# A change to a kernel

A Trainium2 kernel in raw Bass. Each change is traced through the code before it is run; then its result is given, and at the end why.

## The inputs

From the reference program:

~~~python
D_MODEL = 1024
BATCH = 1
SEQ = 512
DEPTH = 2
BLOCK = 128
EPS = 1e-6
HEAD_DIM = 64
SB_HEADS = 8
SW_HEADS = 8
SW_KV_HEADS = 2
SW_GROUP = SW_HEADS // SW_KV_HEADS
WINDOW = 128
SB_WIDTH = SB_HEADS * HEAD_DIM
SW_Q_WIDTH = SW_HEADS * HEAD_DIM
SW_KV_WIDTH = SW_KV_HEADS * HEAD_DIM
EVEN_SPLITS = [SB_WIDTH, SB_WIDTH, SB_WIDTH, SW_Q_WIDTH, SW_KV_WIDTH, SW_KV_WIDTH]
EVEN_IN_WIDTH = sum(EVEN_SPLITS)
EVEN_OUT_WIDTH = SB_WIDTH + SW_Q_WIDTH
REL_BUCKETS = 32
REL_MAX_DIST = 128
MLA_HEADS = 16
MLA_NOPE_DIM = 64
MLA_ROPE_DIM = 32
MLA_V_DIM = 64
MLA_Q_RANK = 384
MLA_KV_RANK = 256
MLA_DOWN_WIDTH = MLA_Q_RANK + MLA_KV_RANK + MLA_ROPE_DIM
ROPE_THETA = 10000.0
FFN_HIDDEN = -(-8 * D_MODEL // (3 * 256)) * 256
N_EVEN = (DEPTH + 1) // 2
N_ODD = DEPTH // 2
F32 = jnp.float32
DEPTH_2 = 1
MIX_DIM = D_MODEL
RWKV_HEADS = 8
RWKV_HEAD_DIM = 64
RWKV_DIM = RWKV_HEADS * RWKV_HEAD_DIM
LORA_W = 64
LORA_A = 64
LORA_G = 128
DIFF_HEADS = 4
DIFF_HEAD_DIM = 64
Q_BLOCK = 128
def setup_inputs(seed=0):
    out = dict(first_inputs(seed))
    for name, value in second_inputs(seed + 1).items():
        if name != "x":
            out[name + "_2"] = value
    return out
def setup_inputs(seed=0):
    import zlib
    import numpy as np
    out = dict(_drawn_inputs(seed))
    spreads = {}
    factors = {'even_sinks': 2.958,
     'mla_q_norm': 8.0,
     'mla_kv_norm': 7.014,
     'k_k_2': 8.0,
     'ln_x_b_2': 5.959,
     'lambda_q1_2': 4.301,
     'lambda_k1_2': 4.157,
     'lambda_q2_2': 5.789,
     'conv_b_2': 3.486}
    for name, (base, spread) in spreads.items():
        noise = np.random.default_rng([zlib.crc32(name.encode()), seed]).standard_normal(out[name].shape)
        drawn = base * np.exp(spread * noise) if base else spread * noise
        out[name] = __import__('jax').numpy.asarray(drawn.astype(out[name].dtype))
    for name, factor in factors.items():
        out[name] = (out[name] * factor).astype(out[name].dtype)
    return out
~~~

## The kernel

This version passes the check below. Parts that the changes do not touch are left out, as marked.

~~~python
from contextlib import ExitStack
import math
import numpy as np
import concourse.bass as bass
from concourse import mybir
F32 = mybir.dt.float32
F32R = mybir.dt.float32r
BF16 = mybir.dt.bfloat16
I32 = mybir.dt.int32
ACT = mybir.ActivationFunctionType
ALU = mybir.AluOpType
AX = mybir.AxisListType
P = 128
SEQ = 512
D = 1024
KT = D // P
ST = SEQ // P
# ... lines 18 to 30 left out
def constants():
    q = np.arange(P)[:, None]
    k = np.arange(P)[None, :]
    cols = []
# ... lines 35 to 130 left out
NORMS = [("even", 8), ("ffn0", 8), ("mla", 8), ("q", 3), ("kv", 2), ("ffn1", 8), ("pre", 8), ("post", 8), ("fpre", 8)]
# ... lines 132 to 137 left out
def build(nc, d, out, scratch, stages):
    units, first = units_of(stages, d)
    NU = len(units)
    norm_use, sq_base, split_base, n_sq, n_split = {}, {}, {}, 0, 0
# ... lines 142 to 155 left out
    with ExitStack() as ctx:
# ... lines 157 to 160 left out
        bank = [ctx.enter_context(nc.psum_tensor(f"bank{i}", [P, 512], F32)) for i in range(8)]
        nconst = d["const_cols"].shape[1]
        con = sb("con", [P, nconst])
# ... lines 164 to 172 left out
        XH = sb("XH", [P, KT, SEQ], F32R)
# ... lines 174 to 207 left out
        setup_loaded = sem("setup_loaded")
# ... lines 209 to 213 left out
        turned = sem("turned")
        turned_out = sem("turned_out")
# ... lines 216 to 225 left out
        sq_ready = sem("sq_ready")
# ... lines 227 to 230 left out
        rstd_ready = sem("rstd_ready")
# ... lines 232 to 235 left out
        norm_hi = sem("norm_hi")
# ... lines 237 to 239 left out
        normed_out = sem("normed_out")
        scaled_out = sem("scaled_out")
# ... lines 242 to 254 left out
        down_ready = sem("down_ready")
# ... lines 256 to 358 left out
        vrow = region(3 * P, 3, P)
# ... lines 360 to 395 left out
        gain_row = arena[:, fin_at:fin_at + D]
        fin = arena[:, fin_at + D:fin_at + D + ST * D].rearrange("p (a n) -> p a n", n=D)
# ... lines 398 to 453 left out
        S = region(512, 2, 4, CH)
# ... lines 455 to 482 left out
        frstd = small[:, 86:90]
# ... lines 484 to 545 left out
        down_base = {s: KT * i for i, s in enumerate(ffn_order)}
# ... lines 547 to 551 left out
            return {"even": (turned_out, 1 + p + 1), "ffn0": (lin_free, out_tiles("even") + p + 1),
                    "mla": (down_added, down_base["ffn0"] + p + 1), "ffn1": (lin_free, out_tiles("mla") + p + 1),
                    "pre": (down_added, down_base["ffn1"] + p + 1), "post": (lin_free, out_tiles("mix2") + p + 1),
                    "fpre": (normed_out, p + 1)}[name]
# ... lines 556 to 558 left out
        def gain_of(name, k):
            return gain12[:, k:k + 1] if name == "pre" else V(GAIN[name][0], GAIN[name][1] + k)
# ... lines 561 to 576 left out
        def units_read():
# ... lines 578 to 580 left out
            for u, (stage, _) in enumerate(units):
# ... lines 582 to 585 left out
                elif stage.endswith("_down") and ffn_name in hid_base:
# ... lines 587 to 589 left out
                    else:
                        read.append((down_ready, down_base[ffn_name] + KT))
# ... lines 592 to 604 left out
        def latent_pair(pp):
# ... lines 606 to 608 left out
            return XH[:, slot, :], XL[:, slot, :]
        LATENT_OUT = (4, 5, 6, 7, 3, 0, 1, 2)
        SCORE = (0, 1, 2, 7)
        def banded_keys(n):
            pair, i = divmod(n, 4)
            tiles = min(i + 1, 2)
            return pair, i, tiles, slice(P * (i + 1 - tiles), P * (i + 1))
# ... lines 616 to 622 left out
        def chunk(n):
            return slice(n * CH, (n + 1) * CH)
        def base_of(h):
            return 64 * (h % 2)
        def side(h):
            return slice(CH * h, CH * (h + 1))
        def quarter(q):
            return slice(BL * q, BL * (q + 1))
# ... lines 631 to 634 left out
        def feature_blocks(x):
            return x.rearrange("p (a b) -> p a b", b=P)
        def token_major(half, t):
            return X[:, 4 * half:4 * half + 4, P * t:P * (t + 1)]
# ... lines 639 to 647 left out
        WSCORE = (4, 5, 6, 2)
        SBOFF = {0: 0, 1: 512, 3: 896, 2: 1024}
        SBANK = {0: (0, 0), 1: (1, 0), 3: (1, 384), 2: (2, 0)}
        SBSET = ((4, 5, 6), (0, 1, 2))
        SBPIECE = (((1, 512, 512), (2, 1024, 256)), ((0, 0, 512),))
        SBOUT = (7, 3)
        KVB = (3, 7)
# ... lines 655 to 662 stand in the diff
                sp.dma_start(dst, src).then_inc(w_loaded[slot], 16)
            def load_plain(u):
                if u >= 2:
                    sp.wait_ge(w_lo_ready, u - 1)
                load(u % 2, units[u][1])
            def by_block(i):
                return inv[i].rearrange("(n q) (r j) -> q r n j", q=4, j=BL)
            def inverse_blocks():
                sp.wait_ge(rw_ak, 4)
                for q in range(4):
                    sp.dma_start(by_block(0)[q], Ak[quarter(q), :, quarter(q % 2)]).then_inc(inv_out, 16)
                sp.wait_ge(inv_out, 64)
                sp.dma_start(Asub.rearrange("p a b -> p (a b)"), inv[0]).then_inc(inv_in, 16)
                sp.wait_ge(inv_solved, 1)
                sp.dma_start(inv[1], XTs.rearrange("p a b -> p (a b)")).then_inc(inv_in, 16)
                sp.wait_ge(inv_solved, 2)
                sp.dma_start(inv[2], Xs.rearrange("p a b -> p (a b)")).then_inc(inv_out, 16)
                sp.wait_ge(inv_in, 32)
                sp.wait_ge(rw_zero, 1)
                for q in range(4):
                    sp.dma_start(XTbd[0][quarter(q), :, quarter(q)], by_block(1)[q][:, 0:16, :]).then_inc(inv_back, 16)
                sp.wait_ge(inv_out, 80)
                for q in range(4):
                    sp.dma_start(Xc[quarter(q), :, :], by_block(2)[q]).then_inc(inv_back, 16)
                sp.wait_ge(rw_zero, 2)
                for q in range(4):
                    sp.dma_start(XTbd[1][quarter(q), :, quarter(q)], by_block(1)[q][:, 16:32, :]).then_inc(inv_late, 16)
            def load_x(f):
                sp.dma_start(xtok[:, :, P * f:P * (f + 1)],
                             d["x"][0].rearrange("(a p) n -> p a n", p=P)[:, :, P * f:P * (f + 1)])\
                    .then_inc(x_loaded[min(f, KT - 2)], 16)
            def half_unit(half):
                rows = slice(KT // 2 * half, KT // 2 * (half + 1))
                return w_raw[:, 0, 1024 * half:1024 * (half + 1)].rearrange("p (t n) -> p t n", n=256), units[0][1][:, rows, :]
            load_x(0)
            sp.dma_start(*half_unit(0)).then_inc(w_first, 16)
            for f in range(1, 4):
                load_x(f)
            sp.dma_start(*half_unit(1)).then_inc(w_loaded[0], 16)
# ... lines 702 to 704 left out
            sp.dma_start(con[:, 2 * P:nconst], d["const_cols"][:, 2 * P:nconst]).then_inc(consts_loaded, 16)
            u = 2
            while u < NU:
                stage = units[u][0]
                if stage.endswith("_up"):
# ... lines 710 to 712 left out
                    with sp.Fori(1, HT // 2) as i:
                        for c, w in enumerate((gate, up)):
                            sp.wait_ge(w_lo_ready, i * 2 + (u + c - 1))
                            load((u + c) % 2, w[:, bass.ds(i * 256, 256)].rearrange("(t p) n -> p t n", p=P))
                    u += HT
                elif stage.startswith("ffn"):
# ... lines 719 to 721 left out
                    with sp.Fori(1, 5) as i:
                        for c in range(2):
                            sp.wait_ge(w_lo_ready, i * 2 + (u + c - 1))
# ... lines 725 to 728 left out
                else:
                    if u == first["mix_out"]:
                        inverse_blocks()
                        sp.wait_ge(rw_al, 2)
                    if u == first["mix_out"] + 1:
                        sp.wait_ge(rw_t, NCH)
                    load_plain(u)
                    u += 1
# ... lines 737 to 744 stand in the diff
                    sp.dma_start(out[0][rows, cols], fin[:, t, cols]).then_inc(stored, 16)
            sp.wait_ge(stored, 16 * 2 * ST)
        @block.gpsimd
        def _(pool):
            links = [0]
            def link(ins):
# ... lines 751 to 753 left out
            def sum_squares(name):
                for k in range(tiles_of[name] - (name == "post")):
                    j = sq_base[name] + k
                    pool.wait_ge(sq_ready, j + 1)
# ... lines 758 to 762 left out
                    else:
                        pool.wait_ge(sq_used, summed(j))
                        pool.tensor_tensor(sq_acc, sq_acc, squares[:, j % 3, :], ALU.add).then_inc(sq_used, 1)
            pool.dma_start(sinks, d["even_sinks"].broadcast_to([P, 8])).then_inc(side_loaded, 16)
            pool.dma_start(tabx[0:32, :], d["rel_bias_table"]).then_inc(side_loaded, 16)
            pool.wait_ge(turned, 9)
            pool.wait_ge(sq_used, ST)
            for parity in range(2):
                rows = slice(64 - 64 * parity, 128 - 64 * parity)
# ... lines 772 to 786 left out
            for s in stages:
# ... lines 788 to 790 left out
                if s in ("ffn0", "ffn1"):
                    sum_squares(s)
                    if s == "ffn1":
                        pool.dma_start(lamv[:, 0:256], d["lambdas"].broadcast_to([P, 256])).then_inc(side_loaded, 16)
                if s == "ffn2":
                    sum_squares("post")
                    at = vcol["ln_ffn_post_2"]
# ... lines 798 to 805 stand in the diff
                if s == "mla":
                    sum_squares("mla")
                    sum_squares("q")
                    sum_squares("kv")
                if s == "mix2":
                    sum_squares("pre")
                    pool.wait_ge(down_added, down_base["ffn1"] + KT)
# ... lines 813 to 816 left out
                    pool.wait_ge(rstd_ready, norm_use["pre"] + 1)
# ... lines 818 to 876 left out
                    inner_rows(0, 1)
                    pool.wait_ge(rw_al, 1)
                    inner_rows(1, NCH)
                    pool.wait_ge(rw_al, 2)
                    for c in range(1, NCH):
                        bonus(c)
                        value_rows(c)
# ... lines 884 to 889 stand in the diff
                act.wait_ge(act_link, links[0])
            def exp_and_log():
                act.preload_act_table_set("natural_log_exp_and_others")
            def split(u):
                if u >= NU:
                    return
                act.wait_ge(w_loaded[u % 2], 16 * (u // 2 + 1))
                if u >= 2:
                    act.wait_ge(*read_of[u - 2])
                for to, frm in split_pieces(u, w_raw, w_hi):
                    last = act.activation(to, frm, ACT.Copy)
                last.then_inc(w_hi_ready, 1)
            def square(j, src, scale):
                if j >= 3:
                    act.wait_ge(sq_used, summed(j - 2))
                act.activation(squares[:, j % 3, :], src, ACT.Square, scale=scale).then_inc(sq_ready, 1)
# ... lines 906 to 909 left out
            def high(name, p):
                k = tile_at(name, p)
                act.wait_ge(*x_ready(name, p))
                act.activation(XH[:, k, :], X[:, k, :], ACT.Copy, scale=gain_of(name, k)).then_inc(norm_hi, 1)
            def feed(name):
                for p in range(KT):
                    high(name, p)
# ... lines 917 to 921 left out
            def up_split():
# ... lines 923 to 925 left out
                act.activation(w_hi[:, u % 2, :], w_raw[:, u % 2, :], ACT.Copy).then_inc(w_hi_ready, 1)
            def turned_kept(k):
                act.wait_ge(turned, 10 + k + 1)
                act.activation(X[:, k, :], bank[TURN_BANK[k]][:, :], ACT.Copy).then_inc(turned_out, 1)
            def own_split(u):
# ... lines 931 to 933 left out
                act.activation(own_hi, w_raw[:, u % 2, :], ACT.Copy).then_inc(w_hi_ready, 1)
            def reciprocal_root(name, to=rstd, eps=epsb[:, 0:1]):
                act.wait_ge(ss_ready, norm_use[name] + 1)
                link(act.activation(to, bank[7][:, :], ACT.Ln, bias=eps))
                act.activation(to, to, ACT.Exp, scale=-0.5).then_inc(rstd_ready, 1)
            def attention(name, between=lambda n: None):
                A = ATT[name]
                groups, g0, h0 = A["list"], A["g0"], A["h0"]
                def evacuate(n):
# ... lines 943 to 948 left out
                    act.activation(PTb[:, g % 2, lo:hi], bank[3 + g % 2][:, lo:hi], ACT.Copy).then_inc(at_pt, 1)
                for n, (h, gi, tiles) in enumerate(groups):
# ... lines 951 to 957 left out
                    for i, k0, nk, c in tiles:
                        last = act.activation(Pb[:, g % 3, c:c + P * nk], src[:, c:c + P * nk], ACT.Exp,
                                              bias=negm[:, hh % 2, i:i + 1],
                                              scale=A["scale"],
# ... lines 962 to 967 left out
            def latent_attention(half):
                A = ATT[f"mla{half}"]
                groups, g0 = A["list"], A["g0"]
                def evacuate(n):
# ... lines 972 to 977 left out
                    act.activation(PTm[:, g % 4, lo:hi], bank[3 + g % 2][:, lo:hi], ACT.Copy).then_inc(at_pt, 1)
                def pair_high(p):
                    act.wait_ge(at_o, g0 + 6 * p + 6)
                    pp = 4 * half + p
                    act.activation(latent_pair(pp)[0], bank[5 + pp % 2][:, :], ACT.Copy).then_inc(ot_hi, 1)
# ... lines 983 to 1000 left out
            def banded_attention():
                def evacuate(n):
# ... lines 1003 to 1006 left out
                    act.activation(PTw[:, n % 4, 0:2 * P * tiles], bank[n % 2][:, 0:2 * P * tiles],
                                   ACT.Copy).then_inc(wn_pt, 1)
                for n in range(16):
# ... lines 1010 to 1013 left out
                    for k in range(2):
                        last = act.activation(Pw[:, n % 4, k, lo:257], Sw[:, n % 2, k, lo:257], ACT.Exp, scale=-1.0,
# ... lines 1016 to 1027 left out
            def even_out_high(m):
                t, at = EVEN_OUT[m]
                act.wait_ge(wn_o, 8 if m < 2 else 16)
                act.activation(XH[:, 4 + t, :], bank[at][:, :], ACT.Copy).then_inc(ot_hi, 1)
            def ln_part(h, piece):
# ... lines 1033 to 1039 left out
                link(act.activation(part, part, ACT.Exp, scale=-1.0))
# ... lines 1041 to 1056 left out
            def out_pair(t):
# ... lines 1058 to 1060 left out
                act.activation(XH[:, t, :], bank[SBOUT[t % 2]][:, :], ACT.Copy).then_inc(sb_ohi, 1)
# ... lines 1062 to 1066 left out
                            highs(name, 0, 5)
                        mean_square(name, 2 * (u - first[stage]) + t)
                    if u == tok_units(stage)[-1]:
                        highs(name, 5, KT)
            def highs(name, k0, k1):
                for k in range(k0, k1):
                    if k < KT - 1:
# ... lines 1074 to 1080 stand in the diff
                    high("even", k)
                act.wait_ge(w_loaded[0], 16)
                act.activation(w_hi[:, 0, 1024:2048], w_raw[:, 0, 1024:2048], ACT.Copy).then_inc(w_hi_ready, 1)
                for k in range(4, KT):
                    high("even", k)
                qkv = tok_units("even_qkv")
                split(qkv[0] + 1)
                for f in range(KT - 1):
                    act.wait_ge(x_loaded[f], 16 if f < KT - 2 else 32)
                for t in range(ST):
                    act.activation(xtok[:, t, :], xtok[:, t, :], ACT.Square,
                                   scale=1.0 / 32, accum_out=xsq[:, t:t + 1]).then_inc(sq_ready, 1)
                reciprocal_root("even")
# ... lines 1094 to 1107 left out
            def ffn_hidden_split(s, u0, j):
                for c in range(2):
                    k = 2 * j + c
                    to = XH[:, k % 4, :] if j else early_hi[:, c, :]
                    act.activation(to, hid[:, k, :], ACT.Copy).then_inc(hs_hi, 1)
            def ffn(s):
                u0, h0 = first[s + "_up"], hid_base[s]
                if s == "ffn2":
                    feed("fpre")
                def up_high(i, last=False):
# ... lines 1118 to 1122 left out
                    act.activation(w_hi[:, (u0 + 1) % 2, :], w_raw[:, (u0 + 1) % 2, :], ACT.Copy).then_inc(w_hi_ready, 1)
                def body(i):
                    for c in range(2):
                        act.wait_ge(g_out, i * 2 + (h0 + c + 1))
                        if s != "ffn2":
# ... lines 1128 to 1130 left out
                        else:
                            act.wait_ge(hid_done, i * 2 + h0)
                            act.activation(cv[:, c, :], raw_u[:, c, :], ACT.Identity, scale=V3(i, c, 2, 0),
                                           bias=VB(i, c, 0)).then_inc(cv_act, 1)
                    if s == "ffn2" and isinstance(i, int) and i == 0:
                        up_high(1)
                    else:
                        act.wait_ge(w_loaded[u0 % 2], i * 16 + 16 * (u0 // 2 + 2))
                        act.wait_ge(g_ready, i * 2 + (h0 + 2))
                        act.activation(w_hi[:, u0 % 2, :], w_raw[:, u0 % 2, :], ACT.Copy).then_inc(w_hi_ready, 1)
                    if s == "ffn2":
                        for c in range(2):
                            act.wait_ge(u_out, i * 2 + (h0 + c + 1))
                            act.activation(cv[:, 2 + c, :], raw_u[:, 2 + c, :], ACT.Identity, scale=V3(i, c, 2, 1),
# ... lines 1145 to 1169 left out
                with act.Fori(0, 4) as i:
                    for c in range(2):
# ... lines 1172 to 1174 left out
                        act.activation(w_hi[:, slot, :], w_raw[:, slot, :], ACT.Copy).then_inc(w_hi_ready, 1)
                        for e in range(2):
                            act.activation(XH[:, 2 * c + e:2 * c + e + 1, :],
                                           hid[:, bass.ds(i * 4 + (4 + 2 * c + e), 1), :], ACT.Copy).then_inc(hs_hi, 1)
# ... lines 1179 to 1188 left out
                if s == "ffn2":
                    for t in range(ST):
                        for n in range(2):
                            i = 2 * t + n
                            act.wait_ge(down_ready, down_base["ffn2"] + i + 1)
                            act.activation(junk[i], bank[i][:, :], ACT.Square, scale=1.0 / 32,
                                           accum_out=fsq[:, i:i + 1]).then_inc(sq_ready, 1)
                        act.wait_ge(out_mean, t + 1)
                        link(act.activation(frstd[:, t:t + 1], fmean[:, t:t + 1], ACT.Ln))
                        act.activation(frstd[:, t:t + 1], frstd[:, t:t + 1], ACT.Exp, scale=-0.5).then_inc(rstd_ready, 1)
            def mla():
# ... lines 1200 to 1212 left out
                for k in range(3):
                    act.wait_ge(xh_free, xh_freed["mla"] + k + 1)
                    act.activation(XH[:, k, :], cq[:, k, :], ACT.Copy, scale=gain_of("q", k)).then_inc(norm_hi, 1)
                reciprocal_root("q", to=rstd1)
                L += 6
                for half in range(2):
                    for u in tok_units(f"mla_q{half}"):
                        split(u + 1)
                        for t in range(4):
                            h = 4 * (u - first[f"mla_q{half}"]) + t
                            act.wait_ge(lin_ready, L + h + 1)
                            act.activation(qc[0:64, h, :], bank[(L + h) % 4][0:64, :], ACT.Copy).then_inc(lin_act, 1)
# ... lines 1225 to 1227 left out
                        if half == 0 and u == first["mla_q0"]:
                            for i in range(2):
                                act.wait_ge(kv_normed, i + 1)
                                act.wait_ge(xh_free, xh_freed["mla"] + 3 + i + 1)
                                act.activation(XH[:, 3 + i, :], cq[:, 3 + i, :], ACT.Copy).then_inc(norm_hi, 1)
                    L += 8
                    for u in tok_units(f"mla_kv{half}"):
                        split(u + 1)
                        for t in range(4):
                            act.wait_ge(lin_ready, L + t + 1)
                            act.activation(kc[0:64, 2 * t, :], bank[(L + t) % 4][0:64, :], ACT.Copy).then_inc(lin_act, 1)
                    if half == 0:
                        act.wait_ge(krope_ready, 1)
                        act.activation(kc[64:128, :, :], krope[64:128, :].unsqueeze(1).broadcast_to([64, 8, SEQ]),
                                       ACT.Copy).then_inc(krope_spread, 1)
# ... lines 1243 to 1245 left out
            def mix2():
# ... lines 1247 to 1257 left out
                act.activation(rstd1, rstd1, ACT.Exp, scale=-0.5).then_inc(first_rstd, 1)
                reciprocal_root("pre", eps=eps2)
                for u in rw:
                    if u > rw[1]:
                        split(u + 1)
                    for t in range(2):
                        j = 2 * (u - rw[0]) + t
                        act.wait_ge(lin_free, L + j + 1)
                        act.activation(rwkv_tile(j), shift[:, j % 3, :], ACT.Identity,
                                       scale=mu1[:, j:j + 1]).then_inc(lin_act, 1)
# ... lines 1268 to 1279 left out
                for t in range(4):
                    if t >= 1:
                        act.wait_ge(rw_keys, t)
                    act.activation(RT[:, 1, :], kk[:, t, :], ACT.Square, scale=V("k_k_2", t)).then_inc(rw_sqs, 1)
# ... lines 1284 to 1292 left out
                    act.activation(RT[:, 0, :], RT[:, 0, :], ACT.Exp, scale=-DS).then_inc(rw_exp, 1)
# ... lines 1294 to 1297 left out
                    act.activation(RT[:, 1, :], RT[:, 1, :], ACT.Exp, scale=-0.5, bias=epsb[:, 2:3]).then_inc(rw_rn, 1)
# ... lines 1299 to 1310 left out
                def token_major(c):
                    act.wait_ge(rw_turn, 2 * c + 1)
                    if c >= 2:
                        act.wait_ge(rw_y, c - 1)
                    act.activation(VAtok[:, c % 2, :, :, :].rearrange("p a t d -> p (a t d)"), bank[6][:, :],
                                   ACT.Copy).then_inc(rw_tok, 1)
                    act.wait_ge(rw_turn, 2 * c + 2)
                    act.activation(KKtok[:, c % 2, :, :], compact(5), ACT.Copy).then_inc(rw_tok, 1)
                def diff_out(t):
                    act.wait_ge(ot_turned, turn_base["mix2"] + t + 1)
                    act.activation(XH[:, 4 + t, :], bank[t][:, :], ACT.Copy, scale=subg).then_inc(ot_hi, 1)
                act.wait_ge(sub_sum, 1)
                link(act.activation(ssd, ssd, ACT.Ln, scale=1.0 / 128, bias=epsb[:, 1:2]))
                act.activation(ssd, ssd, ACT.Exp, scale=-0.5).then_inc(sub_rstd, 1)
# ... lines 1325 to 1328 left out
                for c in range(NCH):
# ... lines 1330 to 1332 left out
                    act.activation(Pn, compact(0), ACT.Copy, scale=-1.0).then_inc(rw_pc, 1)
# ... lines 1334 to 1339 left out
                    act.activation(U, compact(1), ACT.Copy).then_inc(rw_uc, 1)
# ... lines 1341 to 1349 left out
                def group_rstd(t):
# ... lines 1351 to 1355 left out
                    act.activation(XiT[:, t % 2, :], XiT[:, t % 2, :], ACT.Exp, scale=-0.5).then_inc(gn_rstd, 1)
                def group_high(t):
                    act.wait_ge(gn_out, t + 1)
                    act.activation(XH[:, t, :], Xi[:, t % 2, :], ACT.Copy).then_inc(gn_hi, 1)
# ... lines 1360 to 1378 left out
            act.wait_ge(turned_out, 1)
# ... lines 1380 to 1382 left out
        def _(dve):
# ... lines 1384 to 1395 left out
            def low(name, p):
                k = tile_at(name, p)
                dve.wait_ge(norm_hi, split_base[name] + p + 1)
# ... lines 1399 to 1403 left out
            def attention(name, between=lambda n: None):
                A = ATT[name]
# ... lines 1406 to 1419 left out
                    dve.tensor_scalar(negm[:, hh % 2, i0:i1 + 1], rowmax[:, hh % 2, i0:i1 + 1], -A["scale"], None,
                                      ALU.mult).then_inc(at_m, 1)
# ... lines 1422 to 1461 left out
            def banded_attention():
                def maxima(n):
# ... lines 1464 to 1470 left out
                    link(dve.scalar_tensor_tensor(Sw[:, n % 2, :, lo:256], by_key_head(bank[WSCORE[n % 4]], tiles), -0.125,
                                                  two_heads(winbias, pair)[:, :, lo:256], ALU.mult, ALU.add))
# ... lines 1473 to 1489 left out
            def even_out_low(m):
                t, at = EVEN_OUT[m]
                dve.wait_ge(ot_hi, ot_base["even"] + m + 1)
                dve.tensor_tensor(XL[:, 4 + t, :], bank[at][:, :], XH[:, 4 + t, :].bitcast(F32),
                                  ALU.subtract).then_inc(ot_lo, 1)
            def softplus(h, piece):
                dve.wait_ge(sb_ln, 2 * h + piece + 1)
                for b, lo, n in SBPIECE[piece]:
                    last = dve.scalar_tensor_tensor(SBL[h % 4][:, lo:lo + n], bank[SBSET[h % 2][b]][:, 0:n], 0.0,
                                                    SBL[h % 4][:, lo:lo + n], ALU.max, ALU.add)
# ... lines 1500 to 1508 left out
            def out_pair_low(t):
                dve.wait_ge(sb_ohi, t + 1)
                dve.tensor_tensor(XL[:, t, :], bank[SBOUT[t % 2]][:, :], XH[:, t, :].bitcast(F32),
# ... lines 1512 to 1514 left out
                    for piece in range(2):
                        softplus(h, piece)
                        two_parts(h, piece)
                    if h in (5, 7):
                        out_pair_low(h // 2 - 2)
                out_pair_low(2)
# ... lines 1521 to 1528 stand in the diff
                        first_low(0)
                    if f >= 2:
                        low("even", f - 1)
                    if f == 4:
                        dve.wait_ge(w_hi_ready, 2)
                        first_low(1)
                low("even", KT - 1)
                L = lin_base["even"]
                for u in tok_units("even_qkv"):
                    split(u + 1)
                    j = u - first["even_qkv"]
                    if j == 0:
                        for t in range(ST):
                            dve.wait_ge(sq_ready, t + 1)
                            dve.tensor_scalar(sq_acc[:, P * t:P * (t + 1)], ident, xsq[:, t:t + 1], None, ALU.mult)\
                                .then_inc(sq_used, 1)
                        dve.wait_ge(rstd_ready, norm_use["even"] + 1)
# ... lines 1546 to 1571 left out
                    if j == 0:
# ... lines 1573 to 1585 left out
                        dve.tensor_scalar(mu1, vec[:, vcol["mu_shift_2"]:vcol["mu_shift_2"] + 14], -1.0, 1.0, ALU.mult, ALU.add)
                        dve.tensor_scalar(ka1, vec[:, vcol["k_a_2"]:vcol["k_a_2"] + 4], -1.0, 1.0, ALU.mult, ALU.add)
# ... lines 1588 to 1618 left out
                dve.wait_ge(turned, 10)
                dve.tensor_copy(flat, bank[KVB[0]][:, :]).then_inc(turned_out, 1)
# ... lines 1621 to 1623 left out
            def first_low(half):
                cols = slice(1024 * half, 1024 * (half + 1))
                m = dve.tensor_tensor(w_lo[:, 0, cols], w_raw[:, 0, cols], w_hi[:, 0, cols].bitcast(F32), ALU.subtract)
                m.then_inc(w_lo_ready if half else first_lo, 1)
            def residual(stage, L, name):
                for u in tok_units(stage):
                    split(u + 1)
                    for t in range(2):
# ... lines 1632 to 1638 left out
                        dve.tensor_tensor(X[:, n, :], X[:, n, :], bank[(L + n) % 4][:, :], ALU.add).then_inc(lin_free, 1)
# ... lines 1640 to 1649 left out
            def ffn(s):
# ... lines 1651 to 1702 left out
                dve.wait_ge(rstd_ready, norm_use[s if s != "ffn2" else "fpre"] + 1)
# ... lines 1704 to 1716 left out
                with dve.Fori(0, 4) as i:
                    for c in range(2):
# ... lines 1719 to 1722 left out
                        for e in range(2):
                            j = 2 * c + e
                            dve.wait_ge(hs_hi, i * 4 + (hs0 + j + 1))
                            dve.tensor_tensor(XL[:, j:j + 1, :], hid[:, bass.ds(i * 4 + (4 + j), 1), :],
                                              XH[:, j:j + 1, :].bitcast(F32), ALU.subtract).then_inc(hs_lo, 1)
# ... lines 1728 to 1735 left out
                if s == "ffn2":
# ... lines 1737 to 1741 left out
                for p in range(KT):
                    n = DOWN_ORDER[s][p]
                    dve.wait_ge(down_ready, down_base[s] + p + 1)
                    dve.tensor_tensor(X[:, n, :], X[:, n, :], bank[p][:, :], ALU.add).then_inc(down_added, 1)
# ... lines 1746 to 1748 left out
            def add_normed():
                dve.wait_ge(rstd_ready, norm_use["post"] + 1)
                dve.wait_ge(first_normed, KT)
                for k in range(KT):
                    dve.scalar_tensor_tensor(Y2[:, k, :], Y2[:, k, :], gain_of("post", k), rstd,
                                             ALU.mult, ALU.mult).then_inc(scaled_out, 1)
                    dve.wait_ge(scaled_out, k + 1)
                    dve.tensor_tensor(X[:, k, :], X[:, k, :], Y2[:, k, :], ALU.add).then_inc(normed_out, 1)
# ... lines 1757 to 1761 left out
            def sum_square(k):
                j = sq_base["fpre"] + k
                if k == 0:
                    return
                dve.wait_ge(sq_ready, j + 1)
                if k == 1:
                    dve.wait_ge(ss_ready, norm_use["fpre"])
                    dve.tensor_tensor(sq_acc, squares[:, (j - 1) % 3, :], squares[:, j % 3, :], ALU.add).then_inc(sq_used, 2)
                else:
# ... lines 1771 to 1789 stand in the diff
                                         ALU.mult, ALU.add).then_inc(cv_one, 1)
                dve.wait_ge(cv_one, i * 4 + (t + 1))
                dve.scalar_tensor_tensor(cv[:, t, 2:SEQ], raw_u[:, t, 0:SEQ - 2], V3(i, c, 0, half), cv[:, t, 2:SEQ],
                                         ALU.mult, ALU.add).then_inc(cv_done, 1)
            def lambda_sums():
                dve.wait_ge(side_loaded, 48)
# ... lines 1796 to 1799 left out
                dve.tensor_reduce(lam[:, 0:2], t, AX.X, ALU.add).then_inc(lam_prod, 1)
            def rope_table():
# ... lines 1802 to 1807 left out
                link(dve.tensor_scalar(t0, tab, 1.0 / (2 * math.pi), turn, ALU.mult, ALU.add))
                link(dve.tensor_scalar(t0, t0, 12582912.0, 12582912.0, ALU.add, ALU.subtract))
# ... lines 1810 to 1812 left out
                link(dve.scalar_tensor_tensor(tab, t0, -c1, tab, ALU.mult, ALU.add))
                link(dve.scalar_tensor_tensor(tab, t0, -c2, tab, ALU.mult, ALU.add))
                link(dve.scalar_tensor_tensor(tab, t0, -c3, tab, ALU.mult, ALU.add))
                link(dve.tensor_scalar(tab, tab, phase, 3.1415925, ALU.add, ALU.min))
                dve.tensor_scalar(tab, tab, -3.1415925, sign, ALU.max, ALU.mult).then_inc(rope_arg, 1)
            def latent_attention(half):
                A = ATT[f"mla{half}"]
# ... lines 1820 to 1853 left out
            def mla():
                L = lin_base["mla"]
                for u in tok_units("mla_down"):
                    split(u + 1)
                    i = u - first["mla_down"]
                    if i == 0:
                        dve.wait_ge(rstd_ready, norm_use["mla"] + 1)
                    for t in range(2):
# ... lines 1862 to 1865 left out
                        else:
                            for k in range(3):
                                dve.wait_ge(norm_hi, split_base["q"] + k + 1)
# ... lines 1869 to 1880 left out
                            dve.tensor_tensor(krope[64:96, :], krope[64:96, :], rtmp[64:96, 0, :],
                                              ALU.add).then_inc(krope_ready, 1)
                        L += 1
                dve.wait_ge(krope_ready, 1)
                for half in range(2):
                    for u in tok_units(f"mla_q{half}"):
                        split(u + 1)
                        for t in range(4):
# ... lines 1889 to 1894 left out
                            if half == 0 and h == 0:
                                dve.wait_ge(rstd_ready, norm_use["kv"] + 1)
# ... lines 1897 to 1899 left out
                        if half == 0 and u == first["mla_q0"]:
                            for n in range(2):
                                dve.wait_ge(norm_hi, split_base["kv"] + n + 1)
# ... lines 1903 to 1921 left out
            def mix2():
# ... lines 1923 to 1926 left out
                for u in tok_units("rwkv_in"):
# ... lines 1928 to 1930 left out
                    if i == 0:
                        second_squares()
                        dve.wait_ge(sq_used, all_summed("pre"))
                        dve.scalar_tensor_tensor(sq_acc2, sq_acc, EPS, sq_acc2, ALU.mult, ALU.add).then_inc(sq_mixed, 1)
                        split(u + 2)
                        dve.wait_ge(rstd_ready, norm_use["pre"] + 1)
# ... lines 1937 to 1993 left out
                for j in range(4):
                    value(j)
                    dve.wait_ge(rw_vm, j + 1)
                    dve.scalar_tensor_tensor(vv[:, j, :], bank[CENTRE[j]][:, :], -1.0 / 64, vv[:, j, :],
                                             ALU.mult, ALU.add).then_inc(rw_vc, 1)
# ... lines 1999 to 2020 left out
            def second_squares():
                for k in range(KT):
                    j = sq_base["pre"] + KT + k
                    dve.wait_ge(sq_ready, j + 1)
# ... lines 2025 to 2027 left out
                    else:
                        dve.tensor_tensor(sq_acc2, sq_acc2, squares[:, j % 3, :], ALU.add).then_inc(sq_used, 1)
            def shifted(j, acts):
                dve.wait_ge(lin_act, acts)
                to = rwkv_tile(j)
                dve.scalar_tensor_tensor(to[:, 1:SEQ], shift[:, j % 3, 0:SEQ - 1], V("mu_shift_2", j),
                                         to[:, 1:SEQ], ALU.mult, ALU.add).then_inc(shift_in, 1)
# ... lines 2035 to 2058 left out
            def rwkv_chunks():
# ... lines 2060 to 2090 left out
                for c in range(NCH):
# ... lines 2092 to 2107 left out
                    dve.tensor_tensor(y, y, compact(3), ALU.add).then_inc(rw_yc, 1)
# ... lines 2109 to 2146 left out
        def _(pe):
# ... lines 2148 to 2225 left out
            def attention(name, between=lambda n: None):
                A = ATT[name]
# ... lines 2228 to 2279 left out
            def latent_attention(half, L):
                A = ATT[f"mla{half}"]
# ... lines 2282 to 2432 left out
            def even():
# ... lines 2434 to 2672 left out
            def mla():
                L = lin_base["mla"]
                pe.wait_ge(down_added, down_base["ffn0"] + 4)
                for u in tok_units("mla_down"):
                    i = u - first["mla_down"]
                    unit(u)
                    if i == 0:
                        feature_pair(u, 256, (whole(0), whole(P)), L, "mla")
                        L += 2
                        pe.wait_ge(down_added, down_base["ffn0"] + KT)
# ... lines 2683 to 2691 left out
                for half in range(2):
                    for u in tok_units(f"mla_q{half}"):
                        unit(u)
                        for t in range(4):
                            free(L)
                            if half == 0 and t == 0 and u == first["mla_q0"]:
                                pe.wait_ge(norm_lo, split_base["q"] + 3)
# ... lines 2699 to 2702 left out
                    for u in tok_units(f"mla_kv{half}"):
                        unit(u)
                        if half == 0:
                            pe.wait_ge(norm_lo, split_base["kv"] + 2)
                        for t in range(4):
                            free(L)
                            feature_tile(u, 2, D, whole(P * t), P, 3, L).then_inc(lin_ready, 1)
# ... lines 2710 to 2722 left out
            def mix2():
                L = lin_base["mix2"]
                pe.wait_ge(down_added, down_base["ffn1"] + 4)
                for u in tok_units("rwkv_in"):
# ... lines 2727 to 2731 left out
                    else:
                        for t in range(2):
# ... lines 2734 to 2736 left out
                            if j == 1 and t == 0:
                                pe.wait_ge(down_added, down_base["ffn1"] + KT)
                                pe.wait_ge(rstd_ready, norm_use["pre"])
# ... lines 2740 to 2774 left out
                pe.wait_ge(rstd_ready, norm_use["post"])
                pe.wait_ge(sq_used, all_summed("post"))
                pe.matmul(bank[7][:, :], C("ones"), sq_acc, start=True, stop=False)
                pe.wait_ge(sq_ready, LAST_POST + 1)
# ... lines 2779 to 2946 left out
            def group_norm(L):
# ... lines 2948 to 2960 left out
                def rows(k, start=False, stop=False):
                    for t in range(2):
                        for j, (w, x) in enumerate(((hi, XH), (hi, XL), (lo, XH))):
# ... lines 2964 to 2976 left out
                gate(2)
                rows(6)
                variance(3)
                gate(3)
                rows(7)
                for k in range(4):
# ... lines 2983 to 2989 stand in the diff
                m = pe.transpose(bank[0][:, P * j:P * (j + 1)], vrow[:, j, :], ident)
            m.then_inc(turned, 1)
            for s in stages:
                {"even": even, "mla": mla, "mix2": mix2}.get(s, lambda: ffn(s))()
NAMES = ["x", "positions", "attn_norm", "ffn_norm", "even_w_in", "even_sinks", "even_w_out", "rel_bias_table",
         "mla_w_down", "mla_q_norm", "mla_w_uq", "mla_kv_norm", "mla_w_ukv", "mla_w_o", "ffn_w_gate", "ffn_w_up",
# ... lines 2996 to 2998 left out
def kernel(**inputs):
# ... lines 3000 to 3005 left out
    arrays["vec_rows"] = np.concatenate(rows)
    arrays["lambdas"] = np.concatenate([np.asarray(inputs[n]).reshape(1, -1) for n in LAMBDAS], 1)
    arrays["const_cols"] = constants()
# ... lines 3009 to 3013 left out
    out = nc.dram_tensor("out", (1, SEQ, D), F32, kind="ExternalOutput").ap()
# ... lines 3015 to 3017 left out
~~~

## The check

Each version is built for the chip and then run in the instruction-level simulator with its race detector on. The run must end, and the outputs must be finite and agree with the reference within bounds. A version can fail by a data race, a semaphore race, a deadlock, NaN or inf, wrong values, a read of memory that it has not written, or a refusal by the build. The simulator fills memory that was never written with NaN and refuses most reads of bytes that still belong to an earlier tile.

## Change 1, to the kernel above

~~~diff
--- before.py
+++ after.py
@@ -655,8 +655,6 @@
         block = ctx.enter_context(nc.Block())
         @block.sync
         def _(sp):
-            sp.dma_start(con[:, 0:2 * P], d["const_cols"][:, 0:2 * P]).then_inc(setup_loaded, 16)
-            sp.dma_start(vrow[:, :, :], d["vec_rows"].rearrange("(a p) n -> p a n", p=P)).then_inc(setup_loaded, 16)
             def load(slot, src):
                 kt, n = src.shape[1], src.shape[2]
                 dst = w_raw[:, slot, 0:kt * n].rearrange("p (t n) -> p t n", n=n)
@@ -737,8 +735,8 @@
             for t in range(ST):
                 rows = slice(P * t, P * (t + 1))
                 for n in range(2):
-                    if t == ST - 1 and n == 1:
-                        sp.wait_ge(normed_out, KT + 1)
+                    if t == ST - 1:
+                        sp.wait_ge(normed_out, KT + n + 1)
                     else:
                         sp.wait_ge(out_added, 2 * t + n + 1)
                     cols = slice(512 * n, 512 * (n + 1))
@@ -798,8 +796,8 @@
                     gains = d["vec_rows"][at:at + KT, :].rearrange("a p -> (a p)").unsqueeze(0)
                     pool.wait_ge(normed_out, KT)
                     pool.dma_start(gain_row, gains.broadcast_to([P, D])).then_inc(side_loaded, 16)
-                    for t in range(ST):
-                        for n in range(2 if t < ST - 1 else 1):
+                    for t in range(ST - 1):
+                        for n in range(2):
                             o = feature_blocks(fin[:, t, 512 * n:512 * (n + 1)])
                             pool.wait_ge(scaled_out, KT + 2 * t + n + 1)
                             pool.tensor_tensor(o, o, token_major(n, t), ALU.add).then_inc(out_added, 1)
@@ -884,6 +882,8 @@
         @block.scalar
         def _(act):
             links = [0]
+            act.dma_start(con[:, 0:2 * P], d["const_cols"][:, 0:2 * P]).then_inc(setup_loaded, 16)
+            act.dma_start(vrow[:, :, :], d["vec_rows"].rearrange("(a p) n -> p a n", p=P)).then_inc(setup_loaded, 16)
             def link(ins):
                 links[0] += 1
                 ins.then_inc(act_link, 1)
@@ -1074,7 +1074,9 @@
                         act.wait_ge(xh_free, xh_freed[name] + k + 1)
                     high(name, k)
             def even():
-                high("even", 0)
+                act.wait_ge(turned_out, 1)
+                act.wait_ge(turned, 2)
+                act.activation(XH[:, 0, :], bank[4][:, :], ACT.Copy, scale=gain_of("even", 0)).then_inc(norm_hi, 1)
                 act.wait_ge(w_first, 16)
                 act.activation(w_hi[:, 0, 0:1024], w_raw[:, 0, 0:1024], ACT.Copy).then_inc(w_hi_ready, 1)
                 for k in range(1, 4):
@@ -1521,8 +1523,11 @@
             def even():
                 for f in range(KT):
                     dve.wait_ge(turned, f + 2)
+                    if f == 0:
+                        dve.wait_ge(norm_hi, split_base["even"] + 1)
                     dve.tensor_copy(X[:, f, :], bank[4 + f % 4][:, :]).then_inc(turned_out, 1)
                     if f == 0:
+                        dve.wait_ge(turned_out, 2)
                         low("even", 0)
                     if f == 1:
                         dve.wait_ge(w_hi_ready, 1)
@@ -1771,19 +1776,32 @@
                     dve.wait_ge(sq_used, summed(j))
                     dve.tensor_tensor(sq_acc, sq_acc, squares[:, j % 3, :], ALU.add).then_inc(sq_used, 1)
             def last_norm():
+                def gained(n):
+                    cols = slice(512 * n, 512 * (n + 1))
+                    dve.tensor_tensor(fin[:, ST - 1, cols], bank[2 * ST - 2 + n][:, :], gain_row[:, cols], ALU.mult)\
+                       .then_inc(scaled_out, 1)
                 dve.wait_ge(side_loaded, 64)
                 for t in range(ST):
+                    if t == ST - 1:
+                        dve.wait_ge(sq_ready, n_sq + 2 * t + 1)
+                        gained(0)
                     dve.wait_ge(sq_ready, n_sq + 2 * t + 2)
                     dve.scalar_tensor_tensor(fmean[:, t:t + 1], fsq[:, 2 * t:2 * t + 1], EPS, fsq[:, 2 * t + 1:2 * t + 2],
                                              ALU.add, ALU.add).then_inc(out_mean, 1)
+                    if t == ST - 1:
+                        break
                     dve.wait_ge(rstd_ready, len(NORMS) + t + 1)
                     for n in range(2):
                         cols = slice(512 * n, 512 * (n + 1))
                         dve.scalar_tensor_tensor(fin[:, t, cols], bank[2 * t + n][:, :], frstd[:, t:t + 1],
                                                  gain_row[:, cols], ALU.mult, ALU.mult).then_inc(scaled_out, 1)
-                o = feature_blocks(fin[:, ST - 1, 512:D])
+                gained(1)
                 dve.wait_ge(scaled_out, KT + 2 * ST)
-                dve.tensor_tensor(o, o, token_major(1, ST - 1), ALU.add).then_inc(normed_out, 1)
+                dve.wait_ge(rstd_ready, len(NORMS) + ST)
+                for n in range(2):
+                    o = feature_blocks(fin[:, ST - 1, 512 * n:512 * (n + 1)])
+                    dve.scalar_tensor_tensor(o, o, frstd[:, ST - 1:ST], token_major(n, ST - 1), ALU.mult, ALU.add)\
+                       .then_inc(normed_out, 1)
             def taps(i, c, half, t):
                 dve.wait_ge(cv_act, i * 4 + (t + 1))
                 dve.scalar_tensor_tensor(cv[:, t, 1:SEQ], raw_u[:, t, 0:SEQ - 1], V3(i, c, 1, half), cv[:, t, 1:SEQ],
@@ -2983,7 +3001,7 @@
                     pe.wait_ge(gn_lo, k + 1)
                     rows(k, stop=(k == 3))
             pe.wait_ge(setup_ready, 1)
-            for j in range(5):
+            for j in range(4):
                 pe.matmul(bank[2][:, 0:2 * P], sq_acc[:, 0:P], sq_acc[:, 0:2 * P], start=True, stop=True)
             pe.wait_ge(setup_loaded, 32)
             for j in range(3):
~~~

### Trace

1. The diff, hunk by hunk.
 - Sync: the DMAs of `con[:, 0:2 * P]` and `vrow` (`setup_loaded`, 16 each) leave this queue.
 - Sync store loop: for t = 3, both halves wait on `normed_out` at KT+1 and KT+2.
 - Pool: the final add runs for t = 0..2 only, so `out_added` ends at 6.
 - Scalar: the two setup DMAs open this queue.
 - Scalar `even`: the first high part reads `bank[4]` instead of `X[:, 0, :]`.
 - Vector `even`: a `norm_hi` wait before the copy of f = 0 and a `turned_out` wait after it.
 - Vector `last_norm`: the last row is multiplied by gain first, and by `frstd` together with the residual add. Touches banks 6 and 7, `fin[:, 3]`, `scaled_out`, `normed_out`.
 - PE: four warm-up matmuls into `bank[2]` instead of five.

2. Setup DMAs. Does the total or the queue change anything? Two increments of 16 still give 32, and PE does `pe.wait_ge(setup_loaded, 32)` before its transposes of `vrow` with `ident`. The remaining part, `con[:, 2 * P:nconst]`, is on disjoint columns and has `consts_loaded`. The Trainium skill's DMA page gives SP and ACT as the two HWDGE issuers, both running on the same 16 engines, so the ACT queue is a legal issuer for plain copies. The moved DMAs precede every wait printed on the scalar engine, so nothing holds them. PE's wait for the full 32 does not depend on which queue issued them.

3. The first high part. Previously `high("even", 0)` waited `x_ready` = (`turned_out`, 2). Now:
 `act.wait_ge(turned_out, 1)`, `act.wait_ge(turned, 2)`, then a copy of `bank[4]` scaled by `gain_of("even", 0)`.
 The gain needs the vector columns. The old threshold is 1 + p + 1, the first count being for the vector rows' evacuation; that write itself stands in left-out lines. `turned` is 1 after the `vrow` transposes (`m.then_inc(turned, 1)`) and 2 after feature block 0, which is the value Vector also takes for f = 0 (`turned, f + 2`). So the bank is complete when ACT reads it.

4. Do ACT and Vector read `bank[4]` at the same moment? The PSUM page says that even two reads by different engines in one bank and quadrant collide. Vector has `dve.wait_ge(norm_hi, split_base["even"] + 1)` before its copy at f = 0, and that increment is attached to the ACT activation. The reads are therefore serial: ACT, then Vector. At f = 1 Vector reads bank 5, which ACT does not read here. For f = 4, bank 4 is rewritten by PE; its guard is in left-out lines, but any guard on Vector's f = 0 evacuation (`turned_out` 2) now also covers ACT's read, since `turned_out` 2 comes after `norm_hi`.

5. Is there a cycle? Vector at f = 0 needs ACT's first `norm_hi`; ACT needs `turned_out` 1, made before Vector's `even`, and `turned` 2 from PE. Neither needs Vector's f = 0 copy. ACT does not wait for `w_first` until after that activation. For f = 1, ACT's `high("even", 1)` waits `turned_out` 3, which Vector reaches after `low("even", 0)`. No cycle appears.

6. `low("even", 0)` reads `X[:, 0, :]`, written one instruction earlier on Vector. Formerly the `norm_hi` wait implied the copy was finished; that implication is gone. The added `dve.wait_ge(turned_out, 2)` replaces it: increment 1 is the vectors, increment 2 this copy. ACT's own `turned_out` increments come in `turned_kept`, after `turned` 11, so they cannot meet it. X holds an exact fp32 copy of the bank, so high and low parts still match.

7. `last_norm`, t = 0..2. Unchanged: `scaled_out` goes from KT to KT+6, Pool waits KT+2t+n+1, at most KT+6, and `out_added` reaches 6. Sync waits 2t+n+1, at most 6 for t = 2, n = 1. The counts agree.

8. `last_norm`, t = 3. Vector waits `sq_ready` n_sq+7: ACT's square of bank 6 (i = 6) done. `gained(0)` reads `bank[6]` while ACT squares bank 7: different banks. Then `sq_ready` n_sq+8, `fmean`, `out_mean` 4, and `break` skips the old rstd wait and loop. `gained(1)` reads bank 7, whose ACT read is done. `scaled_out` becomes KT+7 and KT+8, and KT + 2·4 = KT+8 is the wait that covers both in-place inputs. ACT, on `out_mean` 4, produces `rstd_ready` len(NORMS)+4, which Vector waits before using `frstd[:, 3:4]`. No circular wait.

9. Operands: `gained` has one PSUM and one SBUF input, within the one-PSUM-input rule. The final op takes `o` and `token_major(n, 3)`, both [128, 4, 128] in SBUF, with a [128, 1] scalar. The product bank·gain·rstd plus X equals the former expression up to rounding.

10. Does `gained(0)` write `fin[:, 3, 0:512]` too early? Earlier that write came after `sq_ready` n_sq+8; now ACT may still be writing `junk[7]` and PE may still be finishing bank 7. The definitions of `junk`, `hid` and `fin_at` are left out. The printed lines show `fin[:, 0]` to `fin[:, 2]` already written while later `junk` writes and down matmuls may run, which suggests a layout apart, but does not settle row 3. This stays a residual risk.

11. `token_major(0, 3)` moves from Pool to Vector. Pool's ordering there came from `scaled_out` KT+7, a Vector increment, and Vector makes its read later in its own stream after `scaled_out` KT+8. Nobody writes X afterwards on printed lines. Pool no longer touches `fin[:, 3]`.

12. `normed_out` is KT after `add_normed`, then KT+1, KT+2 in Vector order. Sync's two last stores wait exactly these; 8 stores meet `16 * 2 * ST` = 128. Pool's wait at KT is met before.

13. PE warm-up: the same scratch `bank[2]`, each with `start=True`; one fewer has no reader depending on it.

14. Weighing: every printed count closes. The riskiest printed access is the ACT read of `bank[4]` beside Vector's copy, closed by the `norm_hi` wait; the unseen layout behind step 10 leaves a possible data race. The forecast is a pass.

Verdict before the run: it passes the check (chance of passing: 83 in 100).

### Result

The version passed the check.

## Why change 1 passed

A near version failed with a data race:

~~~text
PsumBankConflict: PSUM bank conflict (core 0): Activation READ(bank4) and the earlier DVE READ(bank4) both use PSUM bank 4, partitions 0-31, and nothing orders them: the earlier instruction is DVE instruction #9 and engine Activation is only synchronized with DVE instructions through #8.
Prior Instruction I-2996 : DVE TensorCopy wait:S[turned]>=2 out=[dt.float32@X_set:[[4096, 128], [1, 512]]] in=[dt.float32@bank4_set:[[512, 128], [1, 512]]]  update:S[turned_out]++1
[cut]
~~~

From that version to this one (the hunks that bear on the fault; 3 others are left out):

~~~diff
--- before.py
+++ after.py
@@ -1524,6 +1524,9 @@
                 for f in range(KT):
                     dve.wait_ge(turned, f + 2)
+                    if f == 0:
+                        dve.wait_ge(norm_hi, split_base["even"] + 1)
                     dve.tensor_copy(X[:, f, :], bank[4 + f % 4][:, :]).then_inc(turned_out, 1)
                     if f == 0:
+                        dve.wait_ge(turned_out, 2)
                         low("even", 0)
                     if f == 1:
~~~

The weakest place is `bank[4]` in `even`, which the change makes ACT read for the first high part while Vector still copies it to `X[:, 0, :]`. Both engines are released by `turned` 2, so only `dve.wait_ge(norm_hi, split_base["even"] + 1)` separates them: `norm_hi` is raised by ACT's own activation, so the copy starts after that read.

The near version lacks that wait. Its message names the pair: an Activation read of bank4 against Vector's TensorCopy with `wait:S[turned]>=2`, where Activation was synchronized with DVE only through #8 and the copy was #9. ACT's `turned_out` 1 covers an increment before that copy.

The deciding rule is in the message and in the Trainium skill's PSUM page alike: two engines on one bank and quadrant must be ordered, reads included. The page measured the ScalarE read with VectorE read pairing raising the error.

Reading the bank instead of X removes another guarantee. `norm_hi` no longer shows that X is written, so `dve.wait_ge(turned_out, 2)` guards `low("even", 0)`; the near version lacks both waits, and dropping this one alone is not run.

In `last_norm` the same rule is met by `sq_ready` n_sq + 7 before `gained(0)` reads bank 6, and n_sq + 8 before `gained(1)` reads bank 7.

The trace in hindsight. Step 4 decided it: it treated two reads of one bank as a collision and found the `norm_hi` wait that puts ACT's read first. Step 6 found the companion wait, and step 8 placed the reads of banks 6 and 7 behind ACT's squares.



Steps 3 and 4 leaned on left-out lines for the vector rows' evacuation and for PE's later rewrite of bank 4. Step 10 left open whether `fin[:, 3, 0:512]` overlaps `junk[7]` or live data, since `fin_at` and `junk` are not printed. The clean simulator run settles these for the checker; it settles nothing about the chip.

To carry over. When an engine is moved to read a PSUM bank that another engine also evacuates, look for a wait ordering the two reads, and check that data once proven written by the old wait order still has a wait of its own.
